# A change to a kernel

A Trainium2 kernel in Tile. Each change is traced through the code before it is run; then its result is given, and at the end why.

## The inputs

From the reference program:

~~~python
D_MODEL = 1024
BATCH = 1
SEQ = 256
DEPTH = 2
N_EVEN = (DEPTH + 1) // 2
N_ODD = DEPTH // 2
EPS = 1e-6
CHUNK = 128
A_WIDTH = D_MODEL // 2
A_GROUPS = 4
A_HD = A_WIDTH // A_GROUPS
B_WIDTH = D_MODEL // 2
POOL_WINDOWS = (2, 4, 8, 16)
B_GROUPS = len(POOL_WINDOWS)
B_HD = B_WIDTH // B_GROUPS
E_IN = 2 * A_WIDTH + B_WIDTH
E_OUT = A_WIDTH + B_WIDTH
C_WIDTH = D_MODEL // 2
CONV_W = 3
MLA_HEADS = 4
Q_LORA = 256
KV_LORA = 256
QK_NOPE = 128
QK_ROPE = 64
QK_HD = QK_NOPE + QK_ROPE
V_HD = 128
ROPE_THETA = 10000.0
Q_BLOCK = 128
O_IN = 3 * C_WIDTH + Q_LORA + KV_LORA + QK_ROPE
O_OUT = C_WIDTH + MLA_HEADS * V_HD
D_FF = 2816
N_EXPERTS = 8
TOP_K = 2
D_FF_EXPERT = 3584
kernel_name = "hybrid_gmlp_pool_conv_mla_moe_adaln"
_drawn_inputs = setup_inputs
def setup_inputs(seed: int = 0) -> dict:
    key = jax.random.key(seed)
    keys = jax.random.split(key, 40)
    ctr = [0]
    def nrm(shape, scale):
        k = keys[ctr[0]]
        ctr[0] += 1
        return jax.random.normal(k, shape, jnp.float32) * scale
    def gain(shape):
        return 1.0 + nrm(shape, 0.1)
    D = D_MODEL
    return {
        "x": nrm((BATCH, SEQ, D), 1.0),
        "c": nrm((BATCH, D), 1.0),
        "positions": jnp.broadcast_to(jnp.arange(SEQ, dtype=jnp.int32), (BATCH, SEQ)),
        "norm_mix_w": gain((DEPTH, D)),
        "norm_ffn_w": gain((DEPTH, D)),
        "ada_w": nrm((DEPTH, D, 6 * D), D ** -0.5),
        "ada_b": nrm((DEPTH, 6 * D), 0.02),
        "e_w_in": nrm((N_EVEN, D, E_IN), D ** -0.5),
        "a_ln_w": gain((N_EVEN, A_WIDTH)),
        "a_ln_b": nrm((N_EVEN, A_WIDTH), 0.02),
        "a_w_s": nrm((N_EVEN, A_GROUPS, CHUNK, CHUNK), CHUNK ** -0.5),
        "a_b_s": gain((N_EVEN, A_GROUPS, CHUNK)),
        "b_w_grp": nrm((N_EVEN, B_GROUPS, B_HD, B_HD), B_HD ** -0.5),
        "b_scale": gain((N_EVEN, B_WIDTH)),
        "e_w_out": nrm((N_EVEN, E_OUT, D), E_OUT ** -0.5),
        "ffn_w_gu": nrm((N_EVEN, D, 2 * D_FF), D ** -0.5),
        "ffn_w_down": nrm((N_EVEN, D_FF, D), D_FF ** -0.5),
        "o_w_in": nrm((N_ODD, D, O_IN), D ** -0.5),
        "c_conv_w": nrm((N_ODD, CONV_W, C_WIDTH), CONV_W ** -0.5),
        "q_a_norm": gain((N_ODD, Q_LORA)),
        "w_uq": nrm((N_ODD, Q_LORA, MLA_HEADS * QK_HD), Q_LORA ** -0.5),
        "kv_norm": gain((N_ODD, KV_LORA)),
        "w_ukv": nrm((N_ODD, KV_LORA, MLA_HEADS * (QK_NOPE + V_HD)), KV_LORA ** -0.5),
        "q_norm_w": gain((N_ODD, QK_HD)),
        "k_norm_w": gain((N_ODD, QK_HD)),
        "o_w_out": nrm((N_ODD, O_OUT, D), O_OUT ** -0.5),
        "router_w": nrm((N_ODD, D, N_EXPERTS), D ** -0.5),
        "moe_w_gu": nrm((N_ODD, N_EXPERTS, D, 2 * D_FF_EXPERT), D ** -0.5),
        "moe_w_down": nrm((N_ODD, N_EXPERTS, D_FF_EXPERT, D), D_FF_EXPERT ** -0.5),
    }
def setup_inputs(seed=0):
    import zlib
    import numpy as np
    out = dict(_drawn_inputs(seed))
    spreads = {}
    factors = {'a_ln_b': 3.388, 'q_a_norm': 3.818, 'q_norm_w': 4.895, 'k_norm_w': 5.889}
    for name, (base, spread) in spreads.items():
        noise = np.random.default_rng([zlib.crc32(name.encode()), seed]).standard_normal(out[name].shape)
        drawn = base * np.exp(spread * noise) if base else spread * noise
        out[name] = __import__('jax').numpy.asarray(drawn.astype(out[name].dtype))
    for name, factor in factors.items():
        out[name] = (out[name] * factor).astype(out[name].dtype)
    return out
~~~

## The kernel

This version passes the check below. Parts that the changes do not touch are left out, as marked.

~~~python
from contextlib import ExitStack
import concourse.bass as bass
import concourse.tile as tile
from concourse import mybir
from concourse._compat import with_exitstack
F32 = mybir.dt.float32
F32R = mybir.dt.float32r
BF16 = mybir.dt.bfloat16
I32 = mybir.dt.int32
U32 = mybir.dt.uint32
AF = mybir.ActivationFunctionType
OP = mybir.AluOpType
# ... lines 13 to 15 left out
S = 256
# ... lines 17 to 34 left out
def trunk_kernel(ctx, tc, x_in, c_in, pos_in, cols_in, rows_in,
# ... lines 36 to 38 left out
    vec, act, pe, gp, sp = nc.vector, nc.scalar, nc.tensor, nc.gpsimd, nc.sync
    per = ctx.enter_context(tc.tile_pool(name="per", bufs=1))
    ring = ctx.enter_context(tc.tile_pool(name="ring", bufs=RING))
# ... lines 42 to 44 left out
    psT = ctx.enter_context(tc.tile_pool(name="psT", bufs=2, space=PSUM))
# ... lines 46 to 50 left out
    class Phase:
        def __init__(self, name, side="left", **bufs):
            self.cm, self.bufs = tc.tile_pool(name=name, bufs=1, side=side, reuse_waits="tile"), bufs
        def __enter__(self):
            self.p = self.cm.__enter__()
            return self
        def __exit__(self, *a):
            return self.cm.__exit__(*a)
        def tile(self, shape, dt, tag=None, name=None):
            return self.p.tile(shape, dt, tag=tag or name, name=name, bufs=self.bufs.get(tag, 2 if tag else 1))
# ... lines 61 to 67 left out
        t = rings[loads[0] % len(rings)].tile([128, CH], F32, tag="raw", name=nm("raw"))
# ... lines 69 to 72 left out
    class Halves:
# ... lines 74 to 84 left out
        def copy(self, q, raw):
            act.copy(self.to(q), raw[:, q * self.f:(q + 1) * self.f])
        def less(self, q, raw, high, eng=vec):
            eng.tensor_tensor(self.to(q), raw[:, q * self.f:(q + 1) * self.f], high.half(q).bitcast(F32), OP.subtract)
    def high_part(raw, f):
        h = Halves("H", HB, f)
        for q in range(2):
            h.copy(q, raw)
# ... lines 93 to 106 left out
        return psT.tile([128, 512], F32, tag="T", name=nm(n))
    cact = wide.tile([128, D], F32, tag="w4", name="cact")
# ... lines 109 to 128 left out
    vec.tensor_scalar(ident, dist, 0.0, None, op0=OP.is_equal)
    vec.tensor_scalar(upper, dist, 0.0, None, op0=OP.is_ge)
# ... lines 131 to 135 left out
    with Phase("crow") as pool:
# ... lines 137 to 147 left out
    def gate_copy(pool, rows):
        g = pool.tile([128, D], F32, tag="w4", name=nm("grow"))
        for n in range(2):
            act.copy(g[:, n * 512:(n + 1) * 512], rows[n])
# ... lines 152 to 192 left out
    class HT:
# ... lines 194 to 203 left out
        def flip(self, q, tiles=(0, 1), bank=pst):
# ... lines 205 to 212 left out
        def evac(self, q, on_act=False, ac=None):
# ... lines 214 to 216 left out
            dst = self.pool.tile([128, 2, S], F32, tag="w2", name=nm("hf")) if self.split else self.full[:, sl, :]
# ... lines 218 to 224 left out
            if self.split:
                act.copy(self.H[:, sl, :], dst)
# ... lines 227 to 231 left out
        tiles = list(enumerate(outs))
# ... lines 233 to 253 left out
    def store_hl(dH, dL, full, eng=vec):
        act.copy(dH, full)
        eng.tensor_tensor(dL, full, dH.bitcast(F32), OP.subtract)
    class Close:
# ... lines 258 to 270 left out
        def add(self, i, n):
            sl = slice(n * 512, (n + 1) * 512)
            t = self.pool.tile([128, 512], F32, tag="w2", name=nm("res"))
# ... lines 274 to 298 left out
    def router_parts():
# ... lines 300 to 309 left out
        act.copy(shR, ps[:, :NE])
    class Route:
# ... lines 312 to 356 left out
        def order(self, pool, ranks, caps):
# ... lines 358 to 368 left out
            prod, placed = pool.tile([128, 8, NE, NE], F32, tag="w2", name="prod"), pl(8, NE)
# ... lines 370 to 421 left out
    def fetch(upto):
        while fetched[0] < min(upto, len(order)):
# ... lines 424 to 441 left out
        raw, _ = raw_of("ada", l, p, q)
# ... lines 443 to 452 left out
    with Phase("mix0", w8=5, w4=5, w2=6) as pool:
# ... lines 454 to 458 left out
        wsT = pool.tile([128, 4, 128], F32, tag="w2", name="wsT")
        wgrp = pool.tile([128, 4, 128], F32, tag="w2", name="wgrp")
# ... lines 461 to 505 left out
        uT = pool.tile([128, 4, S], F32, tag="w4", name="uT")
# ... lines 507 to 520 left out
        for i in range(2):
            p = pool.tile([128, 512], F32, tag="pp", name=nm("pp"))
            act.copy(p, vp[1][i])
# ... lines 524 to 540 left out
        ybT = pool.tile([128, 4, S], F32, tag="w4", name="ybT")
        pooled = pool.tile([128, 4, S], F32, tag="w4", name="pooled")
        for g2 in range(2):
# ... lines 544 to 551 left out
            act.copy(pooled[:, g2 * 2:g2 * 2 + 2, :], ps)
# ... lines 553 to 574 left out
        yaT = pool.tile([128, 4, S], F32, tag="w4", name="yaT")
# ... lines 576 to 584 left out
        grow = gate_rows(pool, 0, 2)
# ... lines 586 to 603 left out
        cl0 = Close(pool, outs, [eo_part(0, (h0_, l0_)), eo_part(1, (h1_, l1_))], grow)
# ... lines 605 to 617 left out
        raw = [raw_of(*steps[0])[0]]
        H_ = [Halves("H", HB, CH)]
        L_ = [Halves("L", LB, CH)]
        H_[0].copy(0, raw[0])
# ... lines 622 to 629 left out
        H_[0].copy(1, raw[0])
# ... lines 631 to 639 left out
    with Phase("ffn", w8=2, w4=3, w2=3, aH=4, aL=4, sg=3) as pool:
# ... lines 641 to 677 left out
        for s_, st_ in enumerate(steps):
# ... lines 679 to 704 left out
            if s_ == 10:
                grow = gate_rows(pool, 0, 5)
            if s_ == 20:
                rotary()
        cl1 = Close(pool, outs, parts, grow)
        xn = [xnp.tile([128, D], F32, tag="xn", name=nm("xn")) for _ in range(2)]
        wlat = [[], []]
        def cuts(lo, hi):
            while lo < hi:
# ... lines 714 to 716 left out
        def lat_put(c, m):
            raw, f = lat_raw[c]
            for t, at, lo, hi in cuts(c * f, (c + 1) * f):
# ... lines 720 to 722 left out
                if m == 0:
                    (vec.tensor_copy if c == 2 else act.copy)(dst, src)
# ... lines 725 to 749 left out
    with Phase("mix1_late", w4=3, w2=2) as late, ExitStack() as early:
        sm = pool = early.enter_context(Phase("mix1", side="right", w8=2, w4=2, w2=7, cg=1, z=1, sq=1, cv=1, cb=1))
# ... lines 752 to 756 left out
        def lat_h(i, half):
# ... lines 758 to 763 left out
            hf[i, half] = full = pool.tile([128, 4, 128], F32, tag="w2", name=nm("hf"))
# ... lines 765 to 772 left out
        def lat_split(i, half, m):
            at = slice(half * 4, half * 4 + 4), slice(i * 128, (i + 1) * 128)
            if m == 0:
                act.copy(hH[:, at[0], at[1]], hf[i, half])
# ... lines 777 to 817 left out
        grow = gate_copy(late, grows)
# ... lines 819 to 821 left out
        cl = [pool.tile([128, 512], F32, tag="w2", name=nm("cl")) for _ in range(2)]
        for i in range(2):
            act.copy(cl[i][:, 0:256], lat[i][0][:, 0:256])
        for i in range(2):
            vec.tensor_copy(cl[i][:, 256:512], lat[i][1][:, 0:256])
        cqT = [pool.tile([128, 2, S], F32R, tag="w2", name=f"cqT{q}") for q in range(4)]
        for q in range(2):
# ... lines 829 to 833 left out
            full = pool.tile([128, 2, S], F32, tag="w2", name=nm("cf"))
# ... lines 835 to 839 left out
        catcH = late.tile([128, 4, S], F32R, tag="w4", name="catcH")
        catcL = late.tile([128, 4, S], F32R, tag="w4", name="catcL")
# ... lines 842 to 849 left out
        def conv_post(c):
            ps2 = conv.pop(c)
            for cc in range(2):
                ps = ps2[:, cc * 256:(cc + 1) * 256]
                ch, what = divmod(c * 2 + cc, 3)
                if what == 0:
                    conv["cg"] = cg = sm.tile([128, S], F32, tag="cg", name=nm("cg"))
                    act.copy(cg, ps)
# ... lines 858 to 866 left out
                else:
                    cv, b = conv["cv"], sm.tile([128, S], F32, tag="cb", name=nm("cb"))
                    act.copy(b, ps)
# ... lines 870 to 876 left out
        for i in range(2):
            act.copy(kpe[:, i, :], lat[i][0][:, 256:320])
# ... lines 879 to 887 left out
        vec.tensor_scalar(lmv, lss, EPS, None, op0=OP.add)
# ... lines 889 to 932 left out
        for i in range(2):
            act.copy(qn[:, i].rearrange("p h d -> p (h d)"), oq[i][0])
# ... lines 935 to 984 left out
        def flip_heads(n_, p_):
            a = pool.tile([128, 4, S], F32, tag="w4", name=nm("nT"))
            for h2 in range(2):
# ... lines 988 to 994 left out
                else:
                    act.copy(a[:, h2 * 2:h2 * 2 + 2, :], ps)
# ... lines 997 to 1002 left out
            if n_ is kn:
                act.copy(kpT[0:64, 0], pv[0:64])
                act.copy(kpT[64:128, 1], pv[64:128])
            else:
                act.copy(qpT, pv)
# ... lines 1008 to 1017 left out
        def scores(h2, i):
# ... lines 1019 to 1027 left out
            sc = sm.tile([128, 2, S], F32, tag="w2", name=nm("sc"))
# ... lines 1029 to 1036 left out
        def weights(i, sv, sums):
# ... lines 1038 to 1045 left out
            prT = sm.tile([128, 512], F32, tag="w2", name=nm("prT"))
            act.copy(prT[:, :2 * nk], pp[:, :2 * nk])
# ... lines 1048 to 1063 left out
        s1 = scores(*units[1])
        conv_mm(5, w)
        wo = [split_of("oo", 0)]
        s2 = scores(*units[2])
        s3 = scores(*units[3])
        conv_post(5)
        wo.append(split_of("oo", 1))
        p0 = weights(units[0][1], *s0)
        p1 = weights(units[1][1], *s1)
        outs = [[psa() for _ in range(2)] for _ in range(2)]
        mm3_b(outs, *out_part(0, wo[0]), True, False)
        values(*units[0], p0)
        values(*units[1], p1)
        wo.append(split_of("oo", 2))
        p2 = weights(units[2][1], *s2)
        p3_ = weights(units[3][1], *s3)
        router_parts()
        mm3_b(outs, *out_part(1, wo[1]), False, False)
        values(*units[2], p2)
        values(*units[3], p3_)
        early.close()
        sm = pool = late
        wo.append(split_of("oo", 3))
        lgp = [psb("lg"), psb("lg")]
        xT = {}
        def flip(i, n):
            ps = pst()
            for q in range(4):
                k = n * 4 + q
                pe.transpose(ps[:, q * 128:(q + 1) * 128], xs[i][:, k * 128:(k + 1) * 128], ident)
            if (i, n) == (1, 0):
                t = turned.tile([128, 512], F32, tag="xT", name=nm("xT"))
            else:
                if n == 0 or i == 1:
                    xT["wide"] = wide.tile([128, D], F32, tag="w4", name=nm("xT"))
                t = xT["wide"][:, n * 512:(n + 1) * 512]
            xT[i, n] = t = t.rearrange("p (q t) -> p q t", q=4)
            act.copy(t, ps.rearrange("p (q t) -> p q t", q=4))
        def use(i, n):
            t = xT.pop((i, n))
            for q in range(4):
                k = n * 4 + q
                pe.matmul(lgp[i][:, :NE], t[:, q, :], aR[:, k, :], start=(k == 0), stop=(k == KD - 1))
        cl_ = Close(pool, outs, [out_part(c, wo[c]) for c in (2, 3)], grow)
        route = Route(lgp, cl_.ss)
        keep = ctx.enter_context(Phase("keep", side="right", raw=RING2))
        rings[:] = [ring] * 2 + [keep] * RING2 + [ring] * 3
        loads[0] = -1
        turned = early.enter_context(Phase("turned", side="right", xT=1))
        ys = [keep.tile([128, D], F32, name=f"y{i}") for i in range(2)]
        hand = ctx.enter_context(ExitStack())
        hand.enter_context(tc.manual_schedule(engines=MAN | {mybir.EngineType.Pool}))
        cl_.products(0, 0)
        cl_.products(0, 1)
        cl_.add(0, 0)
        cl_.square(0, 0)
        cl_.products(1, 0)
        cl_.add(0, 1)
        cl_.square(0, 1)
        cl_.rstd(0)
        flip(0, 0)
        flip(0, 1)
        cl_.products(1, 1, (0,))
        cl_.add(1, 0)
        cl_.square(1, 0)
        use(0, 0)
        use(0, 1)
        flip(1, 0)
        cl_.products(1, 1, (1,))
        route.top2(0)
        use(1, 0)
        route.place(0)
        cl_.add(1, 1)
        flip(1, 1)
        cl_.square(1, 1)
        cl_.rstd(1)
        use(1, 1)
        early.close()
    dense.close()
    extra = ctx.enter_context(Phase("extra", side="right", raw=1))
# ... lines 1144 to 1150 stand in the diff
        for half in range(2):
            gp.iota(iota2[:, half * 64:half * 64 + 64], pattern=[[1, 64]], base=0, channel_multiplier=0,
                    allow_small_or_imprecise_dtypes=True)
        for n in range(NE):
            gp.memset(ranks[:, n:n + 1], float(RANKS[n]))
            for s_ in range(2):
                gp.memset(caps[:, s_ * NE + n:s_ * NE + n + 1], float(CAPS[n] + 128 * s_))
        class Gather:
            def __init__(self, slots, cap, step):
                self.slots, self.cap, self.step = slots, cap, step
                self.P = pool.tile([128, 2, 128], F32, tag="P", name=nm("P"))
                self.Q = pool.tile([128, 2, 128], F32, tag="Q", name=nm("Q"))
                self.PT = pool.tile([128, S], F32R if cap == 128 else F32, tag="PT", name=nm("PT"))
                if cap == 128:
                    self.H = pool.tile([128, KD, 128], F32R, tag="hgH", name=nm("hgH"))
                    self.L = pool.tile([128, KD, 128], F32R, tag="hgL", name=nm("hgL"))
                else:
                    self.full = pool.tile([128, KD, 64], F32, tag="hgS", name=nm("hgS"))
                self.got = {}
            def rows(self, i):
                vec.tensor_scalar(self.P[:, i, :], iota if self.cap == 128 else iota2,
                                  self.slots[0][i], self.slots[1][i], op0=OP.is_equal, op1=OP.mult)
                vec.tensor_scalar(self.Q[:, i, :self.cap], self.P[:, i, :self.cap], cl_.ss[i][:, 3:4], None, op0=OP.mult)
            def pick(self, n):
                self.got[n] = ps = pst()
                w = self.cap
                for kk in range(self.step):
                    k = n * self.step + kk
                    for i in range(2):
                        pe.matmul(ps[:, kk * w:(kk + 1) * w], xs[i][:, k * 128:(k + 1) * 128], self.Q[:, i, :w],
                                  start=(i == 0), stop=(i == 1))
            def part(self, n):
                ps, w = self.got.pop(n), self.cap
                fl = sm.tile([128, self.step, w], F32, tag="w2", name=nm("hgf"))
                for kk in range(self.step):
                    k = n * self.step + kk
                    vec.tensor_scalar(fl[:, kk, :], ps[:, kk * w:(kk + 1) * w], acolf[:, k:k + 1], shcol[:, k:k + 1],
                                      op0=OP.mult, op1=OP.add)
                at = slice(n * self.step, (n + 1) * self.step)
                store_hl(self.H[:, at, :], self.L[:, at, :], fl)
            def pick64(self, i):
                if i == 0:
                    self.got = [pst(), pst()]
                for k in range(KD):
                    pe.matmul(self.got[k // 4][:, k % 4 * 64:k % 4 * 64 + 64], xs[i][:, k * 128:(k + 1) * 128],
                              self.Q[:, i, :64], start=(i == 0 and k % 4 == 0), stop=(i == 1), skip_group_check=True)
            def part64(self):
                for kk in range(4):
                    for n in range(2):
                        k = n * 4 + kk
                        to, o = self.full[:, k, :], self.got[n][:, kk * 64:kk * 64 + 64]
                        if n == 0:
                            act.activation(to, o, AF.Identity, bias=shcol[:, k:k + 1], scale=acolf[:, k:k + 1])
                        else:
                            vec.tensor_scalar(to, o, acolf[:, k:k + 1], shcol[:, k:k + 1], op0=OP.mult, op1=OP.add)
            def all64(self):
                self.pick64(0)
                self.pick64(1)
                self.part64()
            def back(self):
                ps = pst()
                for i in range(2):
                    pe.transpose(ps[:, i * 128:(i + 1) * 128], self.P[:, i, :], ident)
                act.copy(self.PT, ps[:, :256])
            def all(self):
                self.rows(0)
                self.rows(1)
                for n in range(KD // self.step):
                    self.pick(n)
                    self.part(n)
                self.back()
                return self
        started = set()
        def add_rows(i, n, ps, g):
            sl = slice(n * 512, (n + 1) * 512)
            vec.scalar_tensor_tensor(ys[i][:, sl], ps, g, (ys if (i, n) in started else xs)[i][:, sl], OP.mult, OP.add)
            started.add((i, n))
        def expert(w, e, j, c):
            if isinstance(e, int):
                return w[e, j, c].rearrange("p k n -> p (k n)")
            return w[bass.ds(e, 1), j, c].rearrange("o p k n -> p (o k n)")
        def up_chunk(gu, c, w, g_):
            mm3_b([gu], (c * 2, c * 2 + 1), lambda k, i: g_.H[:, k, :], lambda k, i: g_.L[:, k, :],
                  wcols(w[0], c * 2, D, BD), wcols(w[1], c * 2, D, BD), c == 0, c == 3)
        def up(e, j, g_):
            gu = psa("g"), psa("u")
            for c in range(4):
                up_chunk(gu, c, split(expert(mgu, e, j, c), CH), g_)
            return gu
        def gated(g, u):
            sg = sm.tile([128, 512], F32, tag="w2", name=nm("msg"))
            act.activation(sg, g, AF.Silu)
            vec.tensor_tensor(sg, sg, u, OP.mult)
            return sg
        def flip(sg):
            ps = pst()
            for q in range(4):
                pe.transpose(ps[:, q * 128:(q + 1) * 128], sg[:, q * 128:(q + 1) * 128], ident)
            aH = pool.tile([128, 4, 128], F32R, tag="aTH", name=nm("aTH"))
            aL = pool.tile([128, 4, 128], F32R, tag="aTL", name=nm("aTL"))
            pv = ps.rearrange("p (q t) -> p q t", q=4)
            act.copy(aH, pv)
            vec.tensor_tensor(aL, pv, aH.bitcast(F32), OP.subtract)
            return aH, aL
        def down_chunk(os_, j, c, a, w):
            mm3_b([os_], (c * 2, c * 2 + 1), lambda k, i: a[0][:, k, :], lambda k, i: a[1][:, k, :],
                  wcols(w[0], c * 2, D, BD), wcols(w[1], c * 2, D, BD), j == 0 and c == 0, j == 6 and c == 1)
        def scatter_front(os_, n):
            og = sm.tile([128, 512], F32, tag="w2", name=nm("og"))
            oH = pool.tile([128, 4, 128], F32R, tag="aTH", name=nm("oH")).rearrange("p q t -> p (q t)")
            oL = pool.tile([128, 4, 128], F32R, tag="aTL", name=nm("oL")).rearrange("p q t -> p (q t)")
            vec.tensor_tensor(og, os_[n], grow[:, n * 512:(n + 1) * 512], OP.mult)
            store_hl(oH, oL, og)
            return oH, oL
        def scatter_back(gcol, g_, n, oH, oL):
            for i in range(2):
                ps = pst()
                pe.matmul(ps, g_.PT[:, i * 128:(i + 1) * 128], oH, start=True, stop=False)
                pe.matmul(ps, g_.PT[:, i * 128:(i + 1) * 128], oL, start=False, stop=True)
                add_rows(i, n, ps, gcol[i])
        HALF = (slice(0, 64), slice(64, 128))
        def up2_chunk(gu, c, w, g_):
            for kk in range(2):
                k = c * 2 + kk
                for n in range(2):
                    for h in range(2):
                        lo = kk * D + n * 512 + h * 256
                        pe.matmul(gu[HALF[h], n * 256:(n + 1) * 256], g_.full[:, k, :], w[:, lo:lo + 256],
                                  start=(k == 0 and n == 0), stop=(k == KD - 1), skip_group_check=True)
        def gated2(g, u):
            sg = sm.tile([128, 256], F32, tag="w2", name=nm("msg"))
            act.activation(sg, g, AF.Silu)
            vec.tensor_tensor(sg, sg, u, OP.mult)
            return sg
        def flip2(sg):
            ps = pst()
            for q in range(2):
                pe.transpose(ps[:, q * 128:(q + 1) * 128], sg[:, q * 128:(q + 1) * 128], ident)
            a = pool.tile([128, 2, 2, 64], F32, tag="aTH", name=nm("aS"))
            act.copy(a.rearrange("p q h t -> p (q h t)"), ps[:, 0:256])
            return a
        def down2_chunk(o, j, c, a, w):
            for kk in range(2):
                for h in range(2):
                    pe.matmul(o[HALF[h]], a[:, kk, c, :], w[:, kk * D + h * 512:kk * D + (h + 1) * 512],
# ... lines 1296 to 1302 stand in the diff
                ps = [(psa if last and i else pst)() for _ in range(2)]
                for h in range(2):
                    pe.matmul(ps[h], g_.PT[HALF[h], i * 128:(i + 1) * 128], og[HALF[h]], start=True, stop=True)
                for h in range(2):
                    sl = slice(h * 512, (h + 1) * 512)
                    add_rows(i, h, ps[h], gcol[i])
                    if last:
                        (sp, act)[h].dma_start(out[i * 128:(i + 1) * 128, sl], ys[i][:, sl])
        def slots_of(t, p):
            return [t[:, i, p:p + 1] for i in range(2)], [t[:, 2 + i, p:p + 1] for i in range(2)]
        def gates_of(t, p):
            return [t[:, 4 + i, p:p + 1] for i in range(2)]
        class Work:
            def __init__(self, p, table):
                self.p, self.wide, self.table = p, CAPS[p] == 128, table
                self.e = nc.values_load(index[0:1, p:p + 1], engines=[mybir.EngineType.SP], min_val=0, max_val=NE - 1) if p else 0
                self.slots, self.gcol = slots_of(table, p), gates_of(table, p)
            def gather(self):
                self.g = Gather(self.slots, CAPS[self.p], 2 if self.wide else 8)
                self.g.rows(0)
                self.g.rows(1)
        streams = {k: [(k, p, j) for p in range(NE) if (CAPS[p] == 128) == (k == "L") for j in range(7)] for k in "SL"}
# ... lines 1325 to 1331 stand in the diff
        seq = []
        for t in range(len(blocks) + 1):
            if t < len(blocks):
                k, p, j = blocks[t]
                seq += [(k + "U", p, j, c) for c in range(4)]
            if t:
                k, p, j = blocks[t - 1]
                seq += [(k + "D", p, j, c) for c in range(2)]
        parted = [ev for ev in seq if ev[0][0] == "L"]
        AHEAD, FIRST = 3, seq.index(("LU", 1, 0, 0))
        halves, work, later = [], {}, []
        def at(p):
            if p not in work:
                work[p] = Work(p, placed)
            return work[p]
        def weights(kind, p, j, c):
            return expert(mgu if kind[1] == "U" else mdn, at(p).e, j, c)
        def after(n, f):
            later.append([n, f])
        def tick():
            for item in list(later):
                item[0] -= 1
                if item[0] <= 0:
                    later.remove(item)
                    item[1]()
        acts, sums, outs_ = {}, {}, {}
        follow = {a[n][1]: a[n + 7][1] for a in streams.values() for n in range(0, len(a) - 7, 7)}
        lows = []
        def part_next():
            if lows:
                l_, raw, h_ = lows.pop()
                l_.less(1, raw, h_)
            if parted:
                raw = load(weights(*parted.pop(0)), CH)
                h_, l_ = high_part(raw, CH), Halves("L", LB, CH)
                l_.less(0, raw, h_)
                halves.append((h_, l_))
                lows.append((l_, raw, h_))
        def run(ev):
            kind, p, j, c = ev
            w_ = at(p)
            if kind == "LU":
                if c == 0 and p not in sums:
                    sums[p] = psa("g"), psa("u")
                up_chunk(sums[p], c, halves.pop(0), w_.g)
            elif kind == "LD":
                if (j, c) == (0, 0):
                    outs_[p] = psb("o0"), psb("o1")
                down_chunk(outs_[p], j, c, acts[p, j], halves.pop(0))
            elif kind == "SU":
                if c == 0:
                    sums[p] = psa("gu")
                up2_chunk(sums[p], c, load(weights(*ev), CH), w_.g)
            else:
                if (j, c) == (0, 0):
                    outs_[p] = psa("o")
                down2_chunk(outs_[p], j, c, acts[p, j], load(weights(*ev), CH))
            if kind[1] == "U" and c == 3:
                close_up(kind, p, j)
            if kind[0] == "L":
                part_next()
            if kind[1] == "D" and c == 1 and j == 6:
                (scatter_steps if w_.wide else scatter2_steps)(w_, outs_.pop(p))
            tick()
        def close_up(kind, p, j):
            wide_ = kind[0] == "L"
            if wide_:
                sg = gated(*sums.pop(p))
            else:
                gu = sums.pop(p)
                sg = gated2(gu[:, 0:256], gu[:, 256:512])
            def turn():
                acts[p, j] = (flip if wide_ else flip2)(sg)
            after(3 if wide_ else 1 if (p, j) == (NE - 1, 6) else 2, turn)
            if j == 6 and p in follow:
                gather_steps(follow[p])
        def gather_steps(p):
            w_ = at(p)
            w_.gather()
            if w_.wide:
                for n in range(4):
                    after((1, 1, 3, 4)[n], lambda n=n: w_.g.pick(n))
                    after((1, 1, 3, 4)[n], lambda n=n: w_.g.part(n))
                    if n == 1:
                        after(2, w_.g.back)
            else:
                after(2, w_.g.all64)
                after(2, w_.g.back)
        def scatter_steps(w_, os_):
            st = {}
            def front(n):
                st[n] = scatter_front(os_, n)
            front(0)
            after(2, lambda: scatter_back(w_.gcol, w_.g, 0, *st[0]))
            after(2, lambda: front(1))
            after(4, lambda: scatter_back(w_.gcol, w_.g, 1, *st[1]))
        def scatter2_steps(w_, o):
            og = scatter2_front(o)
            if w_.p == NE - 1:
                scatter2_back(w_.gcol, og, w_.g, True)
            else:
                after(2, lambda: scatter2_back(w_.gcol, og, w_.g))
        cur = Gather(slots_of(stat, 0), 64, 4)
        cur.rows(0)
        cur.pick64(0)
        route.top2(1)
        route.place(1)
        cur.rows(1)
        route.counts()
        cur.pick64(1)
        cur.part64()
        work[0] = Work(0, stat)
        work[0].g = cur
        for n, ev in enumerate(seq):
            run(ev)
            if n == 0:
                placed, index, most, over = route.order(pool, ranks, caps)
                cur.back()
            if n == 1:
# ... lines 1451 to 1459 stand in the diff
                part_next()
        assert not later and not halves
        hand.close()
        rings[:] = [ring]
        with tc.If(nc.values_load(over[0:1, 0:1], min_val=0, max_val=1) > 0):
            with tc.For_i(0, 2 * NE, 1):
                oh = sm.tile([128, 2 * NE], F32, tag="oh", name="oh")
                vec.tensor_scalar(oh, iota[:, :2 * NE], most[:, 0:1], None, op0=OP.is_equal)
                vec.tensor_scalar(most[:, 0:1], most[:, 0:1], 1.0, None, op0=OP.add)
                pick = sm.tile([128, 16], F32, tag="pick", name="pick")
                jk = sm.tile([128, 2 * NE], F32, tag="jk", name="jk")
                oh2 = oh.rearrange("p (s n) -> p s n", s=2)
                for n in range(8):
                    vec.scalar_tensor_tensor(jk.rearrange("p (s n) -> p s n", s=2),
                                             placed[:, n, None, :].to_broadcast([128, 2, NE]), 1.0, oh2,
                                             OP.mult, OP.mult, accum_out=pick[:, n:n + 1])
                vec.scalar_tensor_tensor(jk, caps, 1.0, oh, OP.mult, OP.mult, accum_out=pick[:, 8:9])
                more = sm.tile([128, 2], I32, tag="more", name="more")
                vec.tensor_tensor(more[:, 0:1], pick[:, 6:7], pick[:, 8:9], OP.is_gt)
                vec.tensor_copy(more[:, 1:2], pick[:, 7:8])
                with tc.If(nc.values_load(more[0:1, 0:1], min_val=0, max_val=1) > 0):
                    e = nc.values_load(more[0:1, 1:2], engines=[mybir.EngineType.SP], min_val=0, max_val=NE - 1)
                    pc = [pick[:, n:n + 1] for n in range(6)]
                    vec.tensor_tensor(pick[:, 0:2], pick[:, 0:2], pick[:, 8:9].to_broadcast([128, 2]), OP.subtract)
                    g_ = Gather((pc[0:2], pc[2:4]), 128, 4).all()
                    os_ = [psb("o0"), psb("o1")]
                    for j in range(7):
                        a = flip(gated(*up(e, j, g_)))
                        for c in range(2):
                            down_chunk(os_, j, c, a, split(expert(mdn, e, j, c), CH))
                    for n in range(2):
                        scatter_back(pc[4:6], g_, n, *scatter_front(os_, n))
            finish()
def kernel(**inputs):
    import numpy as np
    import concourse.bacc as _bacc
    from concourse.bass_utils import run_bass_kernel_spmd as _run
    I = {k: np.asarray(v) for k, v in inputs.items()}
    cc = np.ascontiguousarray
    def colpack(v):
        return v.reshape(-1, 128).T
    cols = np.concatenate([colpack(I["norm_mix_w"]), colpack(I["norm_ffn_w"]), colpack(I["ada_b"]),
                           colpack(I["b_scale"]), colpack(I["c_conv_w"]), colpack(I["q_a_norm"]),
                           colpack(I["kv_norm"]), I["q_norm_w"][:, :128].T, I["k_norm_w"][:, :128].T],
                          axis=1)
    rows = np.concatenate([I["a_ln_w"].ravel(), I["a_ln_b"].ravel(), I["a_b_s"].ravel(),
                           np.concatenate([1.0 / np.minimum(np.arange(1, 129), w) for w in (2, 4, 8, 16)]).astype(np.float32),
                           I["q_norm_w"][0, 128:], I["k_norm_w"][0, 128:],
                           (10000.0 ** (-np.arange(0, 64, 2, dtype=np.float64) / 64)).astype(np.float32)])[None]
    ein = I["e_w_in"][0].reshape(8, 128, 1536)
    vp = ein[:, :, 512:].reshape(4, 2, 128, 1024).transpose(0, 2, 1, 3)
    eu = ein[:, :, :512].reshape(8, 128, 2, 256).transpose(2, 1, 0, 3)
    fgu = I["ffn_w_gu"][0].reshape(8, 128, 2, 22, 128).transpose(3, 1, 0, 2, 4).reshape(22, 128, 8, 256)
    oin = I["o_w_in"][0]
    oq = np.concatenate([oin[:, 1536:1792], oin[:, 2048:2112], oin[:, 1792:2048]], axis=1)
    oc = oin[:, :1536].reshape(8, 128, 3, 4, 128)[:, :, [1, 2, 0]].transpose(3, 2, 1, 0, 4)
    oc = oc.reshape(6, 2, 128, 8, 128).transpose(0, 2, 3, 1, 4).reshape(6, 128, 8, 256)
    uq = I["w_uq"][0].reshape(256, 4, 192)
    uq = np.concatenate([uq[:, :, :128].reshape(256, 512), uq[:, :, 128:].reshape(256, 256)], axis=1)
    arrays = {
        "x": I["x"][0], "c": I["c"], "pos": I["positions"][0].reshape(2, 128).T,
        "cols": cols, "rows": rows,
        "ws": I["a_w_s"][0].transpose(2, 0, 1), "wgrp": I["b_w_grp"][0].transpose(1, 0, 2),
        "router": I["router_w"][0].reshape(8, 128, 8).transpose(1, 0, 2),
        "ada": I["ada_w"].transpose(0, 2, 1).reshape(2, 6, 4, 2, 128, 1024).transpose(0, 1, 2, 4, 3, 5),
        "ein_vp": vp, "ein_u": eu,
        "eout": I["e_w_out"][0].reshape(4, 2, 128, 1024).transpose(0, 2, 1, 3),
        "fgu": fgu, "fdn": I["ffn_w_down"][0].reshape(11, 2, 128, 1024).transpose(0, 2, 1, 3),
        "oin_q": oq.reshape(8, 128, 576).transpose(1, 0, 2), "oin_c": oc,
        "uq": uq.reshape(2, 128, 768).transpose(1, 0, 2),
        "ukv": I["w_ukv"][0].reshape(2, 128, 1024).transpose(1, 0, 2),
        "oout": I["o_w_out"][0].reshape(4, 2, 128, 1024).transpose(0, 2, 1, 3),
        "mgu": I["moe_w_gu"][0].reshape(8, 4, 2, 128, 2, 7, 512).transpose(0, 5, 1, 3, 2, 4, 6).reshape(8, 7, 4, 128, 2, 1024),
        "mdn": I["moe_w_down"][0].reshape(8, 7, 2, 2, 128, 1024).transpose(0, 1, 2, 4, 3, 5),
    }
    nc = _bacc.Bacc("TRN2", target_bir_lowering=False, num_devices=1)
    ins, args = {}, []
    for name, a in arrays.items():
        a = cc(a)
        ins[f"in_{name}"] = a
# ... lines 1540 to 1545 left out
~~~

## The check

Each version is built for the chip and then run in the instruction-level simulator with its race detector on. The run must end, and the outputs must be finite and agree with the reference within bounds. A version can fail by a data race, a semaphore race, a deadlock, NaN or inf, wrong values, a read of memory that it has not written, or a refusal by the build. The simulator fills memory that was never written with NaN and refuses most reads of bytes that still belong to an earlier tile. Tile gives a tile its slot at its first write; tiles of one tag take their slots in the order in which the code first writes them, while other ready work may be reordered; a deadlock over slots is found when the kernel is built.

## Change 1, to the kernel above

~~~diff
--- before.py
+++ after.py
@@ -1144,7 +1144,7 @@
     rings.insert(2 + RING2, extra)
     stat = route.stat
     shcol = mods[:, 1, 24:32]
-    with Phase("experts", w4=1, w2=2, aTL=1, hgH=1, hgL=1, hgS=1, P=1, Q=1, PT=3) as pool:
+    with Phase("experts", w4=1, w2=2, aTL=1, hgH=1, hgL=1, hgS=1, P=1, Q=1, PT=4) as pool:
         sm = pool
         iota2 = pool.tile([128, 128], F32, name="iota2")
         ranks, caps = pool.tile([128, NE], F32, name="ranks"), pool.tile([128, 2 * NE], F32, name="caps")
@@ -1296,7 +1296,8 @@
                               start=(j == 0 and c == 0 and kk == 0), stop=(j == 6 and c == 1 and kk == 1))
         def scatter2_front(o):
             og = sm.tile([128, 512], F32, tag="w2", name=nm("og"))
-            vec.tensor_tensor(og, o, grow2, OP.mult)
+            for h in range(2):
+                vec.tensor_tensor(og[HALF[h]], o[HALF[h]], grow[HALF[h], h * 512:(h + 1) * 512], OP.mult)
             return og
         def scatter2_back(gcol, og, g_, last=False):
             for i in range(2):
@@ -1325,7 +1326,7 @@
         blocks, nS, nL = [], len(streams["S"]), len(streams["L"])
         LEAD = 3
         for n in range(nL):
-            while len(blocks) - n < LEAD + (nS - LEAD) * n // nL:
+            while len(blocks) - n < LEAD + (nS - LEAD - 2) * n // nL:
                 blocks.append(streams["S"][len(blocks) - n])
             blocks.append(streams["L"][n])
         blocks += streams["S"][len(blocks) - nL:]
@@ -1451,9 +1452,6 @@
                 grows = [gate_row(1, 5, m, psb()) for m in range(2)]
             if n == 2:
                 grow = gate_copy(pool, grows)
-                grow2 = pool.tile([128, 512], F32, name="grow2")
-                for h in range(2):
-                    act.copy(grow2[HALF[h]], grow[HALF[h], h * 512:(h + 1) * 512])
             if n == FIRST - 5:
                 gather_steps(1)
             if FIRST - 3 <= n < FIRST - 3 + AHEAD:
~~~

### Trace

1. The hunks in order:
- `PT=3` becomes `PT=4`, touching pool tag PT in SBUF.
- `scatter2_front` makes two half-partition multiplies from `grow` instead of one from `grow2`, touching the PSUM tile `o` and the w2 tile `og`.
- The block interleave uses `(nS - LEAD - 2) * n // nL`, altering event order.
- `grow2` and its two ACT copies are removed.

2. Space. A PT tile is 256 × 4 = 1024 bytes per partition, so one more costs 1 KiB. `grow2` was 512 × 4 = 2048 bytes. The phase shrinks by 1 KiB.

3. Is every byte of `og` written, with the same values? For h=0, partitions 0–63 take `o[0:64] * grow[0:64, 0:512]`. For h=1, partitions 64–127 take `grow[64:128, 512:1024]`. `grow2[HALF[h]]` was copied from exactly those slices. Shapes are [64,512] throughout, one input is PSUM and the other SBUF, and both start at the same partition. The single-PSUM-input rule of the Trainium skill's PSUM page is kept.

4. Is `grow` alive there? `gate_copy(pool, grows)` writes all 1024 columns at n == 2. The printed experts code makes no other w4 tile. `scatter_front` reads `grow` from the same scope, even in the fallback loop. The first `scatter2_front` needs D of (0,6), long after n == 2. No other printed line names `grow2`, so no name dangles. The two VectorE writes are disjoint, and Tile makes the later `scatter2_back` matmuls wait on both.

5. Interleave, first trip. At n=0 the bound is 3, so the order is S0 S1 S2 L0. Events are 4 + 6 + 6 = 16 before `("LU", 1, 0, 0)`, so FIRST = 16 as before. `gather_steps(1)` stays at 11 and `part_next` at 13, 14, 15.
Later trips take fewer S blocks. `blocks += streams["S"][len(blocks) - nL:]` appends the rest, so none is lost or repeated. CAPS is in left-out lines, so nS and nL are not known.

6. Could PT run out? An `after(2)` set in U3 fires at D0's tick, so `back` writes the new PT there. If S(p,6) is followed directly by L(q,6), old S PT lives until its scatter at the next U0, new S PT exists, old L PT is live, and new L PT comes at D0. That is four, and three would have blocked. `follow` allows at most two per stream, so PT=4 covers every interleave.

7. P and Q have one slot. A wide gather uses Q for `pick(3)` until the next block's U0 tick. The next possible `rows` is that block's U3, three events later. A narrow gather finishes at D0. Gathers therefore never overlap in either interleave.

8. Does a different neighbour exhaust aTL or w2? Wide `turn` fires at D1's tick. If a wide expert ends and block t is also wide, `scatter_front` takes the only aTL before `flip`. Then VectorE's `aL` waits for `scatter_back`, whose second bank could wait on VectorE, a possible cycle. Such an L-L boundary needs no S at n = 7, 14 or 21.
With nS=nL=28, 23n//28 steps 4→5, 10→11 and 16→17 there, so an S stands between. With nS=35, nL=21, 30/21 exceeds 1, so one always does. With nL=35, n=21 has no S under either formula (10→10 before, 9→9 now), while n=28 steps 13→14 before but 12→12 now. CAPS decides, and this stays a residual risk.

9. w2, two slots, at S(p,6) then L(q,6): `sg` holds one from U3, and `hgf` tiles pass through the other. At D1, `og` takes that one, then `turn` frees `sg` before `part(2)` needs a slot. At U0, `part(3)` reuses the freed slot and `scatter2_back` frees `og`. No cycle.

10. Raw slots: `lows` keeps a raw until the next wide event. Between wide events, S loads number 6 for one or two S blocks in between. The new bound spaces S blocks no denser before the tail. In the tail the last LD calls `part_next`, which flushes `lows`.

11. Tail: the last S expert sends `out` from `ys` after `add_rows`. Wide scatters finish earlier than before, since more S blocks follow them. `turn` for (7,6) fires in its own tick, before the D events.

12. Weighing: the riskiest new access is the half-wise read of `grow`, closed by `grow = gate_copy(pool, grows)` at n == 2. The new schedule's fourth live PT is closed by `PT=4`. The unseen CAPS leaves a small chance of a slot deadlock at an L-L boundary. The forecast is a pass.

Verdict before the run: it passes the check (chance of passing: 87 in 100).

### Result

The version passed the check. It also gave the right result on a Trainium2 chip.

## Why change 1 passed

A near version deadlocked:

~~~text
DeadlockException: Deadlock detected!
Tile PT_1554_7944 (needed by I-7990, InstTensorCopy from kernel.py::1214) is waiting for a slot of tag 'PT' of pool 'experts' (bufs=3); all of that tag's slots are held by PT_1156_6108, PT_1252_6542, PT_1517_7764.
Tile pt_1573_8008 (needed by I-8009, InstMatmult from kernel.py::1180) is waiting for a slot of tag 'T' of pool 'psT' (bufs=2); all of that tag's slots are held by pt_1567_7987, pt_1570_7999.
Tile raw_1628_8261 (needed by I-8262, InstDMACopy from kernel.py::69) is waiting for a slot of tag 'raw' of pool 'ring' (bufs=5); all of that tag's slots are held by raw_1558_7953, raw_1576_8019, raw_1616_8206, raw_1619_8217, raw_1623_8239.
[cut]
~~~

From that version to this one:

~~~diff
--- before.py
+++ after.py
@@ -1145,5 +1145,5 @@
     stat = route.stat
     shcol = mods[:, 1, 24:32]
-    with Phase("experts", w4=1, w2=2, aTL=1, hgH=1, hgL=1, hgS=1, P=1, Q=1, PT=3) as pool:
+    with Phase("experts", w4=1, w2=2, aTL=1, hgH=1, hgL=1, hgS=1, P=1, Q=1, PT=4) as pool:
         sm = pool
         iota2 = pool.tile([128, 128], F32, name="iota2")
@@ -1297,5 +1297,6 @@
         def scatter2_front(o):
             og = sm.tile([128, 512], F32, tag="w2", name=nm("og"))
-            vec.tensor_tensor(og, o, grow2, OP.mult)
+            for h in range(2):
+                vec.tensor_tensor(og[HALF[h]], o[HALF[h]], grow[HALF[h], h * 512:(h + 1) * 512], OP.mult)
             return og
         def scatter2_back(gcol, og, g_, last=False):
@@ -1452,7 +1453,4 @@
             if n == 2:
                 grow = gate_copy(pool, grows)
-                grow2 = pool.tile([128, 512], F32, name="grow2")
-                for h in range(2):
-                    act.copy(grow2[HALF[h]], grow[HALF[h], h * 512:(h + 1) * 512])
             if n == FIRST - 5:
                 gather_steps(1)
~~~

The weak place is tag `PT`. `gather_steps` queues `after(2, w_.g.back)`, and `back` first writes the next expert's PT by `act.copy(self.PT, ps[:, :256])`. The finished expert's PT is still to be read by `g_.PT` in `scatter_back` or `scatter2_back`, which come later in the code. When a narrow and a wide expert end in adjacent blocks, two old and two new PT tiles are live together. `PT=4` gives each a slot.

The near version had `PT=3`. Its message shows this state: PT_1554_7944, needed by a TensorCopy, waits while PT_1156_6108, PT_1252_6542 and PT_1517_7764 hold all three slots. The copy likely keeps its psT bank pt_1567_7987. The matmul I-8009 then waits for a bank, and the scatter matmuls that would free the oldest PT likely stand behind it on TensorE. The raw wait on tag `raw` likely follows from that. Which experts own the ids is not printed, because CAPS is not.

The deciding rule, that a slot is free only after its tile's last reader, comes from the message and Tile's slot rule. The interleave line is the same in both versions, so it is not what separates them.

The trace in hindsight. Step 6 decided it: it counted four live PT tiles and said "three would have blocked", which the near run confirms as a kind of failure.

Step 10 is false in "the last LD calls part_next, which flushes lows". Three parts are made ahead at events 13, 14 and 15, so with N wide events the last load is made at wide event N-3 and flushed at N-2. That is the `LU` event with c = 3 of the final wide block where a narrow block stands just before it, and an `LD` event of the wide block before it otherwise; at the last LD `lows` is already empty.

Steps 8 and 11 rest on the left-out CAPS. The pass settles the slot doubt of step 8 for the CAPS in use; the other splits were not run.

To carry over. When work streams are interleaved differently, count for each tag the tiles live where two streams end in adjacent blocks, from the first write in the new expert's gather to the last scatter read of the old one, and compare with `bufs`.
